# Tree-ancestor masked attention over 96 heads of 512 nodes

A Trainium2 kernel in Tile, and a series of changes to it. Each change is traced through the code, then its result is given.

The kernel treats the 96 heads as 48 pairs and the pairs as 12 groups of eight heads. `transpose` turns keys and queries on TensorE into `kqps` in PSUM and `evac` copies them on VectorE into `kqgs`. `scores1` and `scores2` add a mask-code matmul to the key-query matmul, and ScalarE takes the exponential into `ets` and `e2s`; `values` multiplies by V rows with a column of ones, and `norm` divides by that column. V reaches `vts[0]` or `vts[1]` in ten parts, copied by VectorE, ScalarE and Pool. Pool also issues most loads and stores from a list, `program`, gated by `ready`; Tile derives the waits from the traced accesses, and a tile's slot is handed on only after all accesses to it.

## The reference

~~~python
import numpy as np
def setup_inputs():
    batch, heads, seq, dim = 8, 12, 512, 64
    depth = int(np.log2(seq))
    return {
        "Q": np.random.randn(batch, heads, seq, dim).astype(np.float32),
        "K": np.random.randn(batch, heads, seq, dim).astype(np.float32),
        "V": np.random.randn(batch, heads, seq, dim).astype(np.float32),
    }
def reference(Q: np.ndarray, K: np.ndarray, V: np.ndarray) -> np.ndarray:
    batch, heads, seq, dim = Q.shape
    scale = 1.0 / np.sqrt(dim)
    mask = np.zeros((seq, seq))
    for i in range(seq):
        mask[i, i] = 1
        parent = i
        while parent > 0:
            parent = (parent - 1) // 2
            mask[i, parent] = 1
    scores = np.einsum('bhqd,bhkd->bhqk', Q, K) * scale
    scores = scores + (1 - mask) * (-1e9)
    weights = np.exp(scores - np.max(scores, axis=-1, keepdims=True))
    weights = weights / (np.sum(weights, axis=-1, keepdims=True) + 1e-10)
    return np.einsum('bhqk,bhkd->bhqd', weights, V).astype(np.float32)
import numpy as _np_drawn
_drawn = setup_inputs
def setup_inputs():
    _np_drawn.random.seed(105976188)
    return _drawn()
~~~

## The kernel

This version passes the check below.

~~~python
from contextlib import ExitStack
import numpy as np
import ml_dtypes
import concourse.bass as bass
import concourse.tile as tile
from concourse import bass_utils, mybir
from concourse._compat import with_exitstack
CODE = 2048.0
CODE_ROWS = 40
CODE_BITS = 16
NOUT = 10
BEHIND = 64
LANES = 8
COARSE = range(1, 12)
COARSE_K = range(1, 12)
BESIDE = {"K": range(3, 12), "Q": range(3, 12)}
K_BY_POOL = range(6, 12)
UNITS = (
    ("A", 0), ("B", 0), ("L", 3), ("L", 1), ("A", 3), ("B", 3),
    ("T", 0), ("T", 3), ("T", 2), ("T", 1),
    ("A", 2), ("B", 2), ("L", 0), ("L", 2), ("A", 1), ("B", 1),
)
ROWS = {"T": 0, "L": 32, "A": 64, "B": 96}
TOP = 6
TILE2 = (0, 12, 10, 2)
SELF = (2, 3, 2, 3)
ORDER = (2, 0, 3, 1)
PLACE = (1, 3, 0, 2)
def _psum_unit(u):
    return 9 * (u % 2) + u // 2
def _slot_layout(t):
    found = sorted((_psum_unit(u), ROWS[kind]) for u, (kind, s) in enumerate(UNITS) if s == t)
    return [r for _, r in found], [u for u, _ in found]
def _runs_layout(t):
    found = sorted(
        (u % 8 + 9 * (u < 8), ROWS[kind] // 32) for u, (kind, s) in enumerate(UNITS) if s == t
    )
    units, kinds = [p for p, _ in found], [k for _, k in found]
    for first in range(8):
        for x in range(-3, 4):
            for y in range(-3, 4):
                blocks = [first, first + y, first + x, first + x + y]
                if min(blocks) >= 0 and max(blocks) < 8 and [b % 4 for b in blocks] == kinds:
                    return units, (first, x, y)
    raise AssertionError(kinds)
def _nodes(u0):
    return np.concatenate(
        [4 * (ROWS[kind] + np.arange(32)) + t for kind, t in UNITS[u0:u0 + 4]]
    )
def _path(n):
    return [1.0 if c == "1" else -1.0 for c in bin(n + 1)[3:]]
def _mask_codes():
    k1 = np.zeros((64, 128), np.float32)
    q1 = np.zeros((64, 4, 128), np.float32)
    k2 = np.zeros((64, 128), np.float32)
    q2 = np.zeros((64, 4, 128), np.float32)
    for c, node in enumerate(_nodes(TOP)):
        path = _path(node)
        assert len(path) <= 7
        k1[:len(path), c] = np.array(path) * CODE
        k1[7, c] = -len(path) * CODE
    def bits(place):
        return np.array([1.0 if place >> n & 1 else -1.0 for n in range(5)])
    for c in range(128):
        block, place = divmod(c, 32)
        row = 5 * (block // 2)
        k2[row:row + 5, c] = bits(place) * CODE
        k2[10 + block, c] = CODE
    for t in range(4):
        for p in range(128):
            node = 4 * p + t
            path = _path(node)[:7]
            q1[:len(path), PLACE[t], p] = path
            q1[7, PLACE[t], p] = 1.0
            if p < 32:
                continue
            up = [node]
            while up[-1] > 0:
                up.append((up[-1] - 1) // 2)
            q2[10:14, PLACE[t], p] = -7.0
            tile_nodes = _nodes(TILE2[SELF[t] if p < 64 else t])
            found = [divmod(c, 32) for c in range(128) if tile_nodes[c] in up]
            assert len({block // 2 for block, _ in found}) == len(found)
            for block, place in found:
                row = 5 * (block // 2)
                q2[row:row + 5, PLACE[t], p] = bits(place)
                q2[10 + block, PLACE[t], p] = -5.0
    return np.concatenate([k1, q1.reshape(64, -1), k2, q2.reshape(64, -1)], axis=1)
EYE = ((0, 1, 2), (2, 3, 2), (6, -2, -1), (0, 3, 2), (1, 2, 1))
def _eye_twice():
    return np.concatenate([np.eye(128, dtype=np.float32)] * 2, axis=1)
@with_exitstack
def kernel_body(
    ctx: ExitStack,
    tc: tile.TileContext,
    Q: bass.AP,
    K: bass.AP,
    V: bass.AP,
    out: bass.AP,
):
    nc = tc.nc
    B, H, S, D = Q.shape
    P = nc.NUM_PARTITIONS
    assert S == 512 and D == 64 and P == 128 and (B * H) % 4 == 0
    scale = float(1.0 / np.sqrt(D))
    NH = B * H
    NQ = NH // 4
    NP = 2 * NQ
    KB, VB = 8, 16
    GP = KB // 2
    assert NH % VB == 0
    fp32 = mybir.dt.float32
    bf16 = mybir.dt.bfloat16
    AF = mybir.ActivationFunctionType
    ALU = mybir.AluOpType
    Qr = Q.rearrange("b h (p t) d -> p (b h) (t d)", t=4)
    Kr = K.rearrange("b h (p t) d -> p (b h) (t d)", t=4)
    Vr = V.rearrange("b h (p t) d -> p (b h) (t d)", t=4)
    Qc = Q.rearrange("b h (p s) d -> (b h p) (s d)", s=16)
    Kc = K.rearrange("b h (p s) d -> (b h p) (s d)", s=16)
    Or = out.rearrange("b h (p t) d -> p (b h) (t d)", t=4)
    perm_dram = nc.inline_tensor(_eye_twice().astype(ml_dtypes.bfloat16), name="tree_eye")
    code_dram = nc.inline_tensor(
        _mask_codes()[0:CODE_BITS].astype(ml_dtypes.bfloat16), name="tree_codes"
    )
    ctx.enter_context(tc.manual_schedule())
    consts = ctx.enter_context(tc.tile_pool(name="consts", bufs=1))
    loads = ctx.enter_context(tc.tile_pool(name="loads", bufs=3))
    beside = ctx.enter_context(tc.tile_pool(name="beside", bufs=2))
    vloads = ctx.enter_context(tc.tile_pool(name="vloads", bufs=3))
    work = ctx.enter_context(tc.tile_pool(name="work", bufs=2))
    etpool = ctx.enter_context(tc.tile_pool(name="etpool", bufs=3))
    small = ctx.enter_context(tc.tile_pool(name="small", bufs=4))
    opool = ctx.enter_context(tc.tile_pool(name="opool", bufs=NOUT))
    olast = ctx.enter_context(tc.tile_pool(name="olast", bufs=GP))
    psS = ctx.enter_context(tc.tile_pool(name="psS", bufs=1, space=bass.MemoryType.PSUM))
    psT = ctx.enter_context(tc.tile_pool(name="psT", bufs=1, space=bass.MemoryType.PSUM))
    psO = ctx.enter_context(tc.tile_pool(name="psO", bufs=1, space=bass.MemoryType.PSUM))
    ptile = consts.tile([P, 256], bf16)
    codes = consts.tile([P, 1280], bf16)
    qcoarse = consts.tile([P, 2, 4, 4, 32], bf16)
    mixed = consts.tile([P, 2, 4, 8, 4], bf16)
    first = {}
    for name, src in (("K", Kr), ("Q", Qr)):
        first[name] = olast.tile([P, 2, 4, D], fp32, name="ol")
    def first_load(eng, name, src):
        eng.dma_start(
            out=first[name][:, :, :, :].rearrange("p h t d -> p h (t d)"), in_=src[:, 0:2, :]
        )
    first_load(nc.sync, "K", Kr)
    nc.scalar.dma_start(out=ptile[:, :], in_=perm_dram.ap())
    first_load(nc.scalar, "Q", Qr)
    nc.vector.memset(codes[0:64, :], 0.0)
    nc.sync.dma_start(out=codes[0:CODE_BITS, :], in_=code_dram.ap())
    eye = ptile[:, 0:256]
    def eye_blocks(first, x, y, eye=eye):
        return bass.AP(
            eye.tensor, eye.offset + 32 * first,
            [list(eye.ap[0]), [32 * x, 2], [32 * y, 2], [1, 32]],
        )
    runs = [
        (units, eye_blocks(*blocks, mixed[:, :, :, :, :].rearrange("p n k r h -> p (n k r h)")))
        for units, blocks in map(_runs_layout, range(4))
    ]
    qperm, *perms = [eye_blocks(*e) for e in EYE]
    k1code = codes[:, 0:128]
    q1code = codes[:, 128:640]
    k2code = codes[:, 640:768]
    q2code = codes[:, 768:1280]
    idle = consts.tile([P, 512], bf16)
    nc.vector.memset(idle[:, :], 0.0)
    warm = small.tile([P, 1], fp32, name="warm")
    nc.vector.memset(warm[:, :], 0.0)
    nc.scalar.activation(out=warm[:, :], in_=warm[:, :], func=AF.Exp, scale=scale)
    nc.scalar.copy(out=codes[64:64 + CODE_ROWS, :], in_=codes[0:CODE_ROWS, :])
    NV = 2
    NE = 3
    vts, e2s = [], []
    for n in range(NE):
        e2_n = consts.tile([P, 2, 4, 128], bf16, name=f"e2_{n}")
        nc.vector.memset(e2_n[:, :, :, 0:32], 0.0)
        e2s.append(e2_n)
    for n in range(NV):
        vt_n = consts.tile([P, VB, 5, D + 2], bf16, name=f"vt{n}")
        nc.vector.memset(vt_n[:, :, :, D:D + 1], 1.0)
        vts.append(vt_n)
    def head(i, a):
        g, x = divmod(i, GP)
        return KB * g + GP * a + x if g in COARSE else 2 * i + a
    def eye_order():
        for n in range(2):
            src = eye[:, 0:128].rearrange("p (h k r) -> p k r h", h=4, k=4)
            nc.gpsimd.tensor_copy(out=mixed[:, n, :, :, :], in_=src)
    def code_order(rows):
        for n, code in enumerate((q1code, q2code)):
            src = code[rows:rows + CODE_ROWS, :].rearrange("r (t p x) -> r x t p", t=4, x=4)
            nc.gpsimd.tensor_copy(out=qcoarse[rows:rows + CODE_ROWS, n, :, :, :], in_=src)
    qsts, ksts, vsts = {}, {}, {}
    issued = {(name, h) for name in ("kst", "qst") for h in (0, 1)}
    qTs, kTs, kqps, obs, ets, ofs = {}, {}, {}, {}, {}, {}
    def load(kept, pool, name, size, src, h0, n):
        b = h0 // size
        issued.update((name, h) for h in range(h0, h0 + n))
        if b not in kept:
            kept[b] = pool.tile([P, size, 4, D], bf16, name=name)
        return nc.gpsimd.dma_start(
            out=kept[b][:, h0 % size:h0 % size + n, :, :].rearrange("p h t d -> p h (t d)"),
            in_=src[:, h0:h0 + n, :],
        )
    def load_coarse(kept, name, src, h0, n):
        assert n == KB
        issued.update((name, h) for h in range(h0, h0 + n))
        to = kept[h0 // KB] = loads.tile([P, 2, 16, D], bf16, name=name)
        return nc.gpsimd.dma_start(
            out=to[:, :, :, :].rearrange("p g s d -> p g (s d)"),
            in_=src[32 * h0:32 * (h0 + n), :].rearrange("(g r) c -> r g c", g=2),
        )
    def load_k(h0, n):
        if h0 // KB in COARSE_K:
            return load_coarse(ksts, "kst", Kc, h0, n)
        return load(ksts, loads, "kst", KB, Kr, h0, n)
    def load_q(h0, n):
        if h0 // KB in COARSE:
            return load_coarse(qsts, "qst", Qc, h0, n)
        return load(qsts, loads, "qst", KB, Qr, h0, n)
    def load_v(h0, n):
        return load(vsts, vloads, "vst", VB, Vr, h0, n)
    def spread(copy, o, part, h0, h1):
        vt, vst = vts[o % NV][:, :, :, :], vsts[o][:, :, :, :]
        assert all(("vst", VB * o + h) in issued for h in range(h0, h1))
        vt, vst = vt.bitcast(mybir.dt.uint32), vst.bitcast(mybir.dt.uint32)
        w = D // 2
        if part < 4:
            first, slot, step = ((2, 0, 3), (2, 2, -1), (1, 3, -3), (1, 1, 1))[part]
            src = vst[32:64, h0:h1, slot, :]
            src = bass.AP(
                src.tensor, src.offset, [list(src.ap[0]), list(src.ap[1]), [step * w, 2], [1, w]]
            )
            dst = vt[32 * part:32 * part + 32, h0:h1, first:first + 3:2, 0:w]
        elif part < 6:
            r = part - 4
            src = vst[64:128, h0:h1, r:3 + r:2, :]
            dst = vt[64 * r:64 * r + 64, h0:h1, 1 + r:4 + r:2, 0:w]
        else:
            j = part - 6
            src = vst[0:32, h0:h1, UNITS[TOP + j][1], :]
            dst = vt[32 * j:32 * j + 32, h0:h1, 0, 0:w]
        return copy(out=dst, in_=src)
    def spread_top(o, h0=0, h1=VB):
        for part in range(6, 10):
            spread(nc.gpsimd.tensor_copy, o, part, h0, h1)
        for part in ((), (4, 5), (4, 5), (4, 5, 2))[min(o, 3)]:
            spread(nc.gpsimd.tensor_copy, o, part, h0, h1)
    besides = {}
    def lay_beside(copy, name, g):
        kept = (ksts if name == "K" else qsts)[g]
        to = besides[name, g] = beside.tile([P, GP, 4, 2, D], bf16, name=f"{name}beside")
        dst = to[:, :, :, :, :].bitcast(mybir.dt.uint32)
        src = kept[:, :, :, :].bitcast(mybir.dt.uint32)
        if g not in COARSE:
            src = src.rearrange("p (x a) t w -> p x t a w", a=2)
        elif name == "Q" or g in COARSE_K:
            src = src.rearrange("p a s w -> p s a w")
        else:
            src = src.rearrange("p (a x) t w -> p (x t) a w", a=2)
        if g in COARSE:
            dst = dst.rearrange("p x t a w -> p (x t) a w")
        copy(out=dst, in_=src)
    def lay_q(g):
        lay_beside(nc.gpsimd.tensor_copy, "Q", g)
    def lay_early(g):
        lay_beside(nc.gpsimd.tensor_copy, "K", g)
    halves_of, every = [slice(64 * a, 64 * a + 64) for a in range(2)], slice(0, P)
    def turned(name, g, t, both, single):
        if g in BESIDE[name]:
            return [(every, both(besides[name, g]).rearrange("p a d -> p (a d)"))]
        return [(halves_of[a], single(a)) for a in range(2)]
    def transpose_one(dst, rows, units, src, perm):
        step = units[1] - units[0]
        if units[2] - units[1] == step:
            dst = dst[rows, units[0]:units[3] + 1:step, :]
        else:
            gap = units[2] - units[0]
            dst = dst[rows, units[0]:units[0] + 2 * gap, :].rearrange(
                "p (x y) c -> p x y c", x=2
            )[:, :, 0:2, :]
        nc.tensor.transpose(out=dst, in_=src, identity=perm)
    def transpose_keys(i, kqp, half):
        g, x = divmod(i, GP)
        assert all(("kst", head(i, a)) in issued for a in range(2))
        for t in range(4):
            for rows, src in turned(
                "K", g, t, lambda b: b[:, x, t, :, :], lambda a: ksts[g][:, head(i, a) % KB, t, :]
            ):
                transpose_one(kqp[:, half, :, :], rows, _slot_layout(t)[1], src, perms[t])
    def transpose_rows(i, x):
        g = i // GP
        for half in range(2):
            j = 2 * x + half
            for t, (units, perm) in enumerate(runs):
                for rows, src in turned(
                    "K", g, t, lambda b: b[:, j, t, :, :], lambda a: ksts[g][:, a, 4 * j + t, :]
                ):
                    dst = kqps[i][rows, half, units[0], :]
                    dst = bass.AP(
                        dst.tensor, dst.offset,
                        [list(dst.ap[0])] + [[32 * (u - units[0]), 2] for u in units[2:0:-1]] + [[1, 32]],
                    )
                    nc.tensor.transpose(out=dst, in_=src, identity=perm)
    def transpose_coarse(i):
        g, x = divmod(i, GP)
        kqps[i] = kqps[i - 1] if x == 3 else psT.tile([P, 2, 32, 32], bf16, name="kqp")
        if x < 2 and g in COARSE_K:
            assert all(("kst", h) in issued for h in range(KB * g, KB * g + KB))
            return transpose_rows(i, x)
        if x < 2:
            for half in range(2):
                transpose_keys(GP * g + 2 * x + half, kqps[i], half)
            return
        assert all(("qst", h) in issued for h in range(KB * g, KB * g + KB))
        for half in range(2):
            for y, t in enumerate(ORDER):
                four = 2 * x - 4 + half
                for rows, src in turned(
                    "Q", g, t, lambda b: b[:, four, t, :, :], lambda a: qsts[g][:, a, 4 * four + t, :]
                ):
                    u = 16 * half + y
                    dst = kqps[i][rows, x - 2, u:u + 13:4, :]
                    nc.tensor.transpose(out=dst, in_=src, identity=eye[:, 0:128])
    def transpose(i, halves=(0, 1)):
        g = i // GP
        if g in COARSE:
            return transpose_coarse(i)
        if 0 in halves:
            kqps[i] = psT.tile([P, 2, 32, 32], bf16, name="kqp")
            transpose_keys(i, kqps[i], 0)
        assert all(("qst", h) in issued for h in (2 * i, 2 * i + 1))
        for y, t in enumerate(ORDER if 1 in halves else ()):
            for rows, src in turned(
                "Q", g, t, lambda b: b[:, i % GP, t, :, :], lambda a: qsts[g][:, 2 * i % KB + a, t, :]
            ):
                units = [2 * y, 2 * y + 1, 2 * y + 9, 2 * y + 10]
                transpose_one(kqps[i][:, 1, :, :], rows, units, src, qperm)
    kqgs = {}
    def key_columns(i):
        whole = kqgs[i // GP][:, 0, :, :, :].rearrange("p x u c -> p (x u c)")
        return whole.rearrange("p (n j) -> p n j", j=16)
    def evac(i):
        g, x = divmod(i, GP)
        if x == 0 and g in COARSE_K:
            kqgs[g] = work.tile([P, 2, GP, 16, 32], bf16, name="kq")
        elif x == 0:
            kqgs[g] = work.tile([P, GP, 2, 16, 32], bf16, name="kq")
        if g in COARSE_K:
            dst = kqgs[g][:, 1, 2 * (x % 2):2 * (x % 2) + 2, :, :]
        elif g in COARSE:
            dst = kqgs[g][:, 2 * (x % 2):2 * (x % 2) + 2, x // 2, :, :]
        else:
            dst = kqgs[g][:, x, :, :, :]
        if g in COARSE and x >= 2:
            dst = kqgs[g][:, 1, :, :, :].rearrange("p k u c -> p (k u c)")
            src = kqps[i][:, :, :, :].rearrange("p k u c -> p (k u c)")
            return nc.vector.tensor_copy(out=dst, in_=src) if x == 3 else None
        if g in COARSE_K:
            src = kqps[i][:, :, 9, :]
            src = bass.AP(
                src.tensor, src.offset,
                [list(src.ap[0]), [-9 * 32, 2], [4, 64], [1024, 2], [1, 4]],
            )
            dst = key_columns(i)[:, :, 8 * x:8 * x + 8].rearrange("p (g n) (j h) -> p g n j h", g=2, j=2)
            return nc.vector.tensor_copy(out=dst, in_=src)
        src = kqps[i][:, :, 0:18, :]
        src = bass.AP(
            src.tensor, src.offset,
            [list(src.ap[0]), [1024, 2], [32, 8], [9 * 32, 2], [1, 32]],
        )
        nc.vector.tensor_copy(
            out=dst.rearrange("p k (x y) c -> p k x y c", y=2), in_=src
        )
    def keys(i, a, u):
        g, x = divmod(i, GP)
        if g in COARSE_K:
            whole = kqgs[g][64 * a:64 * a + 64, 0, :, :, :].rearrange("p x u c -> p (x u c)")
            return whole[:, 128 * u + x:128 * (u + 4):GP]
        return kqgs[g][64 * a:64 * a + 64, x, 0, u:u + 4, :].rearrange("p u c -> p (u c)")
    def columns(g, whole, lo, hi):
        whole = whole.rearrange("p (x c) -> p x c", x=4)
        if g in COARSE:
            return whole[:, :, lo // 4:hi // 4]
        return whole.rearrange("p x c -> p (x c)")[:, lo:hi]
    def queries(i, a, lo, hi):
        g, x = divmod(i, GP)
        rows = slice(64 * a, 64 * a + 64)
        if g in COARSE:
            every_four = kqgs[g][rows, 1, :, :, :] if g in COARSE_K else kqgs[g][rows, :, 1, :, :]
            return every_four[:, :, 4 * x:4 * x + 4, :].rearrange("p x t c -> p x (t c)")[
                :, :, lo // 4:hi // 4
            ]
        return kqgs[g][rows, x, 1, :, :].rearrange("p u c -> p (u c)")[:, lo:hi]
    def query_codes(i, a, n, lo, hi):
        g = i // GP
        rows = slice(64 * a, 64 * a + CODE_ROWS)
        if g in COARSE:
            whole = qcoarse[rows, n, :, :, :].rearrange("p x t c -> p (x t c)")
        else:
            whole = (q1code, q2code)[n][rows, :]
        return columns(g, whole, lo, hi)
    def scores1(i):
        g = i // GP
        sp = psS.tile([P, 2, 512], fp32, name="s1")
        for a in range(2):
            nc.tensor.matmul(
                out=columns(g, sp[:, a, :], 0, 512), lhsT=k1code[64 * a:64 * a + CODE_ROWS, :],
                rhs=query_codes(i, a, 0, 0, 512), start=True, stop=False,
            )
        for a in range(2):
            nc.tensor.matmul(
                out=columns(g, sp[:, a, :], 0, 512), lhsT=keys(i, a, TOP),
                rhs=queries(i, a, 0, 512), start=False, stop=True,
            )
        et = etpool.tile([P, 2, 4, 128], bf16, name="e1")
        if g in COARSE:
            dst = et[:, :, :, :].rearrange("p a t (c x) -> p a (t c) x", x=4)
            src = sp[:, :, :].rearrange("p a (x c) -> p a c x", x=4)
        else:
            dst = et[:, :, :, :].rearrange("p a t c -> p (a t c)")
            src = sp[:, :, :].rearrange("p a c -> p (a c)")
        nc.scalar.activation(out=dst, in_=src, func=AF.Exp, scale=scale)
        ets[i] = et
    def scores2(i):
        g = i // GP
        sp = psS.tile([P, 2, 4, 128], fp32, name="s2")
        flat = sp[:, :, :, :].rearrange("p a t c -> p a (t c)")
        for a in range(2):
            nc.tensor.matmul(
                out=columns(g, flat[:, a, :], 32, 512), lhsT=k2code[64 * a:64 * a + CODE_ROWS, :],
                rhs=query_codes(i, a, 1, 32, 512), start=True, stop=False,
            )
        for t, lo, hi in ((2, 32, 192), (0, 192, 256), (3, 288, 448), (1, 448, 512)):
            for a in range(2):
                nc.tensor.matmul(
                    out=columns(g, flat[:, a, :], lo, hi), lhsT=keys(i, a, TILE2[t]),
                    rhs=queries(i, a, lo, hi), start=False, stop=t == 1,
                )
        dst, src = e2s[i % NE][:, :, :, 32:128], sp[:, :, :, 32:128]
        if g in COARSE:
            src = sp[:, :, :, :].rearrange("p a x (t c) -> p a t c x", t=4)[:, :, :, 8:32, :]
            pieces = [
                (dst[:, a, :, :].rearrange("p t (c x) -> p t c x", x=4), src[:, a, :, :, :])
                for a in range(2)
            ]
        else:
            pieces = [
                (dst.rearrange("p a t c -> p (a t) c"), src.rearrange("p a t c -> p (a t) c"))
            ]
        for dst, src in pieces:
            nc.scalar.activation(out=dst, in_=src, func=AF.Exp, scale=scale)
    def values(i):
        if i < NP - 1:
            obs[i] = ob = psO.tile([P, 2, 512], fp32, name="ob")
        else:
            obs[i] = ob = psS.tile([P, 2, 512], fp32, name="s1")
        e1, e2, vt = ets[i], e2s[i % NE], vts[(2 * i // VB) % NV]
        def product(e, a, t, tile_v, lo=0, hi=128, **flags):
            nc.tensor.matmul(
                out=ob[lo:hi, a, 65 * t:65 * t + 65],
                lhsT=e[:, a, PLACE[t], lo:hi],
                rhs=vt[:, head(i, a) % VB, tile_v, 0:D + 1],
                **flags,
            )
        def halves(a):
            for t in (0, 1):
                product(e2, a, t, 1 + SELF[t], 0, 64, start=False, stop=t == 1)
                product(e2, a, t, 1 + t, 64, 128, start=False, stop=t == 1)
        for a in range(2):
            for t in range(4):
                product(e1, a, t, 0, start=t == 0, stop=False)
            for t in (2, 3):
                product(e2, a, t, 1 + t, start=False, stop=False)
            if i == NP - 1:
                halves(a)
        if i < NP - 1:
            for a in range(2):
                halves(a)
    def norm(i):
        g = i // GP
        if i >= NP - GP:
            ofs[i] = olast.tile([P, 2, 4, D], fp32, name="ol")
        elif i % GP == 0:
            ofs[g] = opool.tile([P, KB, 4, D], fp32, name="of")
        o4 = obs[i][:, :, 0:260].rearrange("p a (t c) -> p a t c", c=D + 1)
        rec = small.tile([P, 2, 4, 1], fp32, name="rec")
        first, last = head(i, 0) % KB, head(i, 1) % KB
        for a, n in ((0, 2),) if i < NP - 1 else ((0, 1), (1, 1)):
            nc.vector.reciprocal(out=rec[:, a:a + n, :, :], in_=o4[:, a:a + n, :, D:D + 1])
            if i >= NP - GP:
                dst = ofs[i][:, a:a + n, :, :]
            elif n == 2:
                dst = ofs[g][:, first:last + 1:last - first, :, :]
            nc.vector.tensor_tensor(
                out=dst,
                in0=o4[:, a:a + n, :, 0:D],
                in1=rec[:, a:a + n, :, :].to_broadcast([P, n, 4, D]),
                op=ALU.mult,
            )
    def store(eng, g):
        return eng.dma_start(
            out=Or[:, KB * g:KB * g + KB, :],
            in_=ofs[g][:, :, :, :].rearrange("p h t d -> p h (t d)"),
        )
    def store_pair(eng, i, a=0, n=2):
        h0, h1 = head(i, 0), head(i, 1)
        heads = slice(h0, h1 + 1, h1 - h0) if n == 2 else slice(head(i, a), head(i, a) + 1)
        return eng.dma_start(
            out=Or[:, heads, :],
            in_=ofs[i][:, a:a + n, :, :].rearrange("p h t d -> p h (t d)"),
        )
    def pool_program():
        K_BEFORE = {
            6: (load_k, 8 * KB, KB), 10: (spread_top, 5, 0, KB), 11: (store, nc.gpsimd, 5),
        }
        Q_BEFORE = {
            3: (load_k, 5 * KB, KB), 4: (load_k, 6 * KB, KB), 5: (spread_top, 3, 0, KB), 6: (spread_top, 3, KB, VB),
            9: (spread_top, 4, KB, VB), 10: (spread_top, 5, KB, VB),
        }
        ops = [
            (load_k, 2, 2), (load_q, 2, 2), (load_v, 0, 8), (load_k, 4, 4),
            (load_q, 4, 2), (load_q, 6, 2), (load_k, 8, 8), (load_q, 8, 8), (eye_order,),
            (load_v, 8, 8), (code_order, 0), (code_order, 64),
            (load_k, 16, 8), (load_q, 16, 8), (load_v, 16, 8),
            (load_k, 24, 8), (load_q, 24, 8), (load_v, 24, 8),
            (load_k, 32, 8), (spread_top, 0, KB, VB), (spread_top, 1, 0, KB),
            (load_v, 32, 8), (load_q, 32, 8), (load_k, 40, 8),
            (spread_top, 1, KB, VB),
        ]
        stored = 0
        for h in range(40, NH, KB):
            if h == 40:
                ops += [(load_v, h, KB), (load_q, h, KB)]
            else:
                ops += [(load_k, h, KB), (load_q, h, KB)]
            if h + KB < NH:
                ops.append((load_v, h + KB, KB))
            if h % VB == KB:
                ops.append((spread_top, h // VB, 0, KB))
            elif h >= 48:
                ops.append((spread_top, h // VB - 1, KB, VB))
            while KB * stored + KB + BEHIND <= h + KB:
                ops.append((store, nc.gpsimd, stored))
                stored += 1
        ops.append((spread_top, NH // VB - 1, KB, VB))
        ops += [(store, nc.gpsimd, q) for q in range(stored, NH // KB - 1)]
        ops += [(store_pair, nc.gpsimd, i) for i in (NP - 4, NP - 3)]
        for g in BESIDE["Q"]:
            if g in Q_BEFORE:
                ops.insert(ops.index(Q_BEFORE[g]), (lay_q, g))
                continue
            at = ops.index((load_q, KB * g, KB)) + 1
            behind = 0
            while behind < LANES:
                behind += {load_k: 1, load_q: 1, load_v: 1, store: 2, store_pair: 1}.get(ops[at][0], 0)
                at += 1
            ops.insert(at, (lay_q, g))
        for g in K_BY_POOL:
            before = K_BEFORE.get(g, (lay_q, g))
            ops.insert(ops.index(before), (lay_early, g))
        return ops
    def ready(op, i):
        f, args = op[0], op[1:]
        if f in (load_k, load_q):
            g = args[0] // KB - 3
            name = "K" if f is load_k else "Q"
            return (name, g) in besides if g in BESIDE[name] else done >= GP * (g + 1)
        if f in (code_order, eye_order):
            return True
        if f in (lay_q, lay_early):
            return done >= GP * (args[0] - 1)
        if f is load_v:
            return 2 * i >= args[0] + args[1] - 3 * VB
        if f is spread_top:
            return 2 * i >= VB * (args[0] + 1 - NV)
        if f is store_pair:
            return i > args[1]
        return i >= GP * (args[1] + 1)
    BY_VECTOR = {
        0: [(0, 0, 0, 8), (0, 7, 0, 8), (0, 2, 0, 8), (0, 6, 0, 8), (0, 9, 0, 4), (0, 3, 0, 8), (0, 8, 4, 8)],
        1: [(0, 4, 4, 8)],
        2: [(0, 1, 4, 8)],
        3: [(0, 4, 8, 16), (0, 5, 8, 16)],
        4: [(0, 3, 8, 16), (0, 0, 8, 16)],
        7: [(1, 1, 0, 8), (1, 3, 0, 8)],
        8: [(1, 0, 0, 8)],
        11: [(1, 1, 8, 16), (1, 3, 8, 16)],
        12: [(1, 0, 8, 16)],
        13: [(2, 2, 0, 8)],
        14: [(2, 3, 0, 8)],
        15: [(2, 0, 0, 8)],
        17: [(2, 2, 8, 16)],
        18: [(2, 3, 8, 16)],
        19: [(2, 0, 8, 16)],
    }
    BY_SCALAR = {
        0: [(0, 8, 0, 4), (0, 1, 0, 4), (0, 4, 0, 4), (0, 5, 0, 8)],
        2: [(0, 9, 4, 8)],
        4: [(0, 1, 8, 16), (0, 2, 8, 16)],
        8: [(1, 2, 0, 8)],
        12: [(1, 2, 8, 16)],
        15: [(2, 1, 0, 8)],
        18: [(2, 1, 8, 16)],
    }
    STEADY_VECTOR = {0: 0, 1: 1, 3: 3}
    STEADY_SCALAR = {}
    def spread_by(copy, table, steady, i):
        todo = list(table.get(i, []))
        for lead, h0 in ((4, 0), (0, 8)):
            o, j = divmod(i + lead, 8)
            if o >= 3 and o < NH // VB and j in steady:
                todo.append((o, steady[j], h0, h0 + 8))
        for args in todo:
            spread(copy, *args)
    program = pool_program()
    def pool(i):
        while program and ready(program[0], i):
            op = program.pop(0)
            op[0](*op[1:])
    def spin(name, n):
        pool, shape = (psS, [P, 2, 512]) if name == "s1" else (psO, [P, 2, 512])
        tile = pool.tile(shape, fp32, name=name)
        for _ in range(n):
            nc.tensor.matmul(
                out=tile[:, 0, :], lhsT=idle[:, 0:128], rhs=idle[:, :], start=True, stop=True
            )
    def lay_k(i):
        for g in BESIDE["K"]:
            if g not in K_BY_POOL and i == K_TURN.get(g, GP * g - 7):
                lay_beside(nc.vector.tensor_copy, "K", g)
    spin("s1", 9)
    for kept, name, src in ((ksts, "kst", "K"), (qsts, "qst", "Q")):
        kept[0] = loads.tile([P, KB, 4, D], bf16, name=name)
        nc.vector.tensor_copy(out=kept[0][:, 0:2, :, :], in_=first[src][:, :, :, :])
    TWICE = (9,)
    K_TURN = {3: 7, 4: 10, 5: 14}
    FIRST = ['XKSQ', 'SXXXKXQDVAT', 'SVATT', 'SVTT', 'STV', 'STVD']
    done = 1
    pool(-1)
    transpose(0)
    evac(0)
    valued = False
    for i in range(NP + 1):
        steps = FIRST[i] if i < len(FIRST) else "STVT" if i in TWICE else "SVT" if i == 8 else "STV"
        for n, step in enumerate(steps):
            if step == "S" and i < NP:
                scores1(i)
                scores2(i)
            if step == "V" and i >= 1:
                values(i - 1)
                norm(i - 1)
                valued = True
            if step == "T" and done < NP:
                transpose(done)
                evac(done)
                done += 1
                if "T" not in steps[n + 1:]:
                    lay_k(i)
            if step == "K":
                transpose(done, (0,))
            if step == "Q":
                transpose(done, (1,))
                evac(done)
                done += 1
            if step == "X":
                spin("s1" if valued else "ob", 2)
            if step == "D":
                spread_by(nc.vector.tensor_copy, BY_VECTOR, STEADY_VECTOR, i)
            if step == "A":
                spread_by(nc.scalar.copy, BY_SCALAR, STEADY_SCALAR, i)
        if "D" not in steps:
            spread_by(nc.vector.tensor_copy, BY_VECTOR, STEADY_VECTOR, i)
        if "A" not in steps:
            spread_by(nc.scalar.copy, BY_SCALAR, STEADY_SCALAR, i)
        if "T" not in steps:
            lay_k(i)
        pool(i)
        if i == NP - 1:
            store_pair(nc.sync, NP - 2)
    assert not program
    store_pair(nc.sync, NP - 1, 0, 1)
    store_pair(nc.scalar, NP - 1, 1, 1)
_INS = ['Q', 'K', 'V']
_OUTS = [((8, 12, 512, 64), 'float32')]
def kernel(**inputs):
    import numpy as _np
    import concourse.bacc as _bacc
    import concourse.tile as _tile
    from concourse import mybir as _mybir
    from concourse.bass_utils import run_bass_kernel_spmd as _run
    nc = _bacc.Bacc("TRN2", target_bir_lowering=False, num_devices=1)
    arrays, args = {}, []
    for name in _INS:
        a = _np.ascontiguousarray(inputs[name])
        if a.dtype.kind in "iu":
            a = a.astype(_np.int64)
        arrays[f"in_{name}_dram"] = a
        args.append(nc.dram_tensor(f"in_{name}_dram", a.shape, _mybir.dt.from_np(a.dtype), kind="ExternalInput").ap())
    for i, (shape, dtype) in enumerate(_OUTS):
        dt = _mybir.dt.from_np(_np.dtype(dtype))
        args.append(nc.dram_tensor(f"out_{i}_dram", shape, dt, kind="ExternalOutput").ap())
    with _tile.TileContext(nc) as tc:
        kernel_body(tc, *args)
    r = _run(nc, [arrays], core_ids=[0])
    got = tuple(r.results[0][f"out_{i}_dram"] for i in range(len(_OUTS)))
    return got[0]
~~~

## The check

Each version is built for the chip and then run in the instruction-level simulator with its race detector on. The run must end, and the outputs must be finite and agree with the reference within bounds. A version can fail by a data race (a PSUM bank conflict among them), a semaphore race, a deadlock, NaN or inf, wrong values, a read of memory that it has not written, or a refusal by the build. The simulator fills memory that was never written with NaN and refuses most reads of bytes that still belong to an earlier tile. Tile gives a tile its slot at its first write; tiles of one tag take their slots in the order in which the code first writes them, while other ready work may be reordered; a deadlock over slots is found when the kernel is built.

## Change 1, to the kernel above

~~~diff
--- before.py
+++ after.py
@@ -289,18 +289,16 @@
         g, x = divmod(i, GP)
         assert all(("kst", head(i, a)) in issued for a in range(2))
         for t in range(4):
-            for rows, src in turned(
-                "K", g, t, lambda b: b[:, x, t, :, :], lambda a: ksts[g][:, head(i, a) % KB, t, :]
-            ):
+            for a, rows in enumerate(halves_of):
+                src = ksts[g][:, head(i, a) % KB, t, :]
                 transpose_one(kqp[:, half, :, :], rows, _slot_layout(t)[1], src, perms[t])
     def transpose_rows(i, x):
         g = i // GP
         for half in range(2):
             j = 2 * x + half
             for t, (units, perm) in enumerate(runs):
-                for rows, src in turned(
-                    "K", g, t, lambda b: b[:, j, t, :, :], lambda a: ksts[g][:, a, 4 * j + t, :]
-                ):
+                for a, rows in enumerate(halves_of):
+                    src = ksts[g][:, a, 4 * j + t, :]
                     dst = kqps[i][rows, half, units[0], :]
                     dst = bass.AP(
                         dst.tensor, dst.offset,
~~~

Key transposes now read each head's half directly from `ksts` with two half-row transposes in every group, while the key copies in `besides` are still made. Two things are to be checked: whether each `ksts[g]` keeps its `loads` slot until its last transpose without a circular wait on `load_k`, and whether the half transposes fill `kqps` in the layout `evac` expects.

`ready` lets a K load out once `("K", g)` is in `besides`, and this can come before the transposes that read the slot. The load of heads 72 to 79 is emitted in `pool(16)`, with `done` at 22, behind `lay_early(6)`. It takes the slot of `ksts[6]`, whose last reader is `transpose(25)` in turn 20. Ahead of that transpose come scores up to 20 and values up to 18; their Pool inputs, `lay_q(5)`, `spread_top` of block 2 and the load of `ksts[6]`, all stand before the waiting load in `program`. The loads at 48, 56 and 88 wait for transposes 13, 17 and 33, again with the matching inputs ahead. Pool waits and no circle closes.

`besides["K", g][p, j, t, a, :]` was a copy of `ksts[g][p, a, 4 * j + t, :]`, so output row 64a + d was element d of the four heads in half a of the group. Each half transpose puts these values into `halves_of[a]` with the same blocks and `perm`. Both halves precede `evac`, which reads 128 rows, and by the Trainium skill's PSUM page a 2-byte transpose overwrites and never accumulates.

Verdict: it passes the check.

Result: the version passed the check.

## Change 2, to the kernel above

~~~diff
--- before.py
+++ after.py
@@ -298,9 +298,8 @@
         for half in range(2):
             j = 2 * x + half
             for t, (units, perm) in enumerate(runs):
-                for rows, src in turned(
-                    "K", g, t, lambda b: b[:, j, t, :, :], lambda a: ksts[g][:, a, 4 * j + t, :]
-                ):
+                for a, rows in enumerate(halves_of):
+                    src = ksts[g][:, a, 4 * j + t, :]
                     dst = kqps[i][rows, half, units[0], :]
                     dst = bass.AP(
                         dst.tensor, dst.offset,
@@ -630,57 +629,55 @@
             nc.tensor.matmul(
                 out=tile[:, 0, :], lhsT=idle[:, 0:128], rhs=idle[:, :], start=True, stop=True
             )
-    def lay_k(i):
-        for g in BESIDE["K"]:
-            if g not in K_BY_POOL and i == K_TURN.get(g, GP * g - 7):
-                lay_beside(nc.vector.tensor_copy, "K", g)
     spin("s1", 9)
     for kept, name, src in ((ksts, "kst", "K"), (qsts, "qst", "Q")):
         kept[0] = loads.tile([P, KB, 4, D], bf16, name=name)
         nc.vector.tensor_copy(out=kept[0][:, 0:2, :, :], in_=first[src][:, :, :, :])
-    TWICE = (9,)
-    K_TURN = {3: 7, 4: 10, 5: 14}
-    FIRST = ['XKSQ', 'SXXXKXQDVAT', 'SVATT', 'SVTT', 'STV', 'STVD']
-    done = 1
+    EARLY = "X K S Q S X6 K X Q D0 V A0 T D1 A1 S V A2 T T D2 S V T T D3 A3 S T V D4 A4 S T V D5"
+    TURNS = {7: 'S T L3 V', 8: 'S V T', 9: 'S T V T', 10: 'S T L4 V', 14: 'S T L5 V'}
+    done, scored, valued = 1, 0, 0
     pool(-1)
     transpose(0)
     evac(0)
-    valued = False
-    for i in range(NP + 1):
-        steps = FIRST[i] if i < len(FIRST) else "STVT" if i in TWICE else "SVT" if i == 8 else "STV"
-        for n, step in enumerate(steps):
-            if step == "S" and i < NP:
-                scores1(i)
-                scores2(i)
-            if step == "V" and i >= 1:
-                values(i - 1)
-                norm(i - 1)
-                valued = True
-            if step == "T" and done < NP:
-                transpose(done)
-                evac(done)
-                done += 1
-                if "T" not in steps[n + 1:]:
-                    lay_k(i)
-            if step == "K":
-                transpose(done, (0,))
-            if step == "Q":
-                transpose(done, (1,))
-                evac(done)
-                done += 1
-            if step == "X":
-                spin("s1" if valued else "ob", 2)
-            if step == "D":
-                spread_by(nc.vector.tensor_copy, BY_VECTOR, STEADY_VECTOR, i)
-            if step == "A":
-                spread_by(nc.scalar.copy, BY_SCALAR, STEADY_SCALAR, i)
-        if "D" not in steps:
-            spread_by(nc.vector.tensor_copy, BY_VECTOR, STEADY_VECTOR, i)
-        if "A" not in steps:
-            spread_by(nc.scalar.copy, BY_SCALAR, STEADY_SCALAR, i)
-        if "T" not in steps:
-            lay_k(i)
-        pool(i)
+    def step(token):
+        nonlocal done, scored, valued
+        kind, n = token[0], token[1:]
+        if kind == "S" and scored < NP:
+            scores1(scored)
+            scores2(scored)
+            scored += 1
+        if kind == "V" and valued < NP:
+            values(valued)
+            norm(valued)
+            valued += 1
+        if kind in "TK" and done < NP:
+            transpose(done, (0, 1) if kind == "T" else (0,))
+        if kind == "Q":
+            transpose(done, (1,))
+        if kind in "TQ" and done < NP:
+            evac(done)
+            done += 1
+        if kind == "X":
+            spin("s1" if valued else "ob", int(n or 2))
+        if kind == "D":
+            for args in BY_VECTOR.get(int(n), []):
+                spread(nc.vector.tensor_copy, *args)
+        if kind == "A":
+            for args in BY_SCALAR.get(int(n), []):
+                spread(nc.scalar.copy, *args)
+        if kind == "L":
+            lay_beside(nc.vector.tensor_copy, "K", int(n))
+    for token in EARLY.split():
+        step(token)
+        if token[0] in "STVQ":
+            pool(valued)
+    for i in range(scored, NP + 1):
+        turn = "S T V" if i not in TURNS else TURNS[i]
+        for token in turn.split():
+            step(token)
+        spread_by(nc.vector.tensor_copy, BY_VECTOR, STEADY_VECTOR, i)
+        spread_by(nc.scalar.copy, BY_SCALAR, STEADY_SCALAR, i)
+        pool(valued)
         if i == NP - 1:
             store_pair(nc.sync, NP - 2)
     assert not program
~~~

Coarse key transposes read `ksts` in halves, and the main loop becomes a token schedule, `EARLY` and `TURNS`, with its own counters. Two things are to be checked: whether `ksts[g]` keeps its slot until `transpose_rows` has read it although `load_k` is gated on `besides`, and whether every piece of `vts[0]` that `values(0)` reads is written before it in `EARLY`.

A slot is handed on only after every access to its tile, transposes included. The load of heads 48 to 55 is emitted in `pool(8)`, after `L3` of turn 7, with `done` at 13. It waits for `transpose(13)` in turn 9, and the work before that, `scores1(9)` and `scores2(9)`, uses `kqgs[2]`, already filled. The slot is kept and Pool's wait ends.

The first `V` stands in "Q D0 V A0" and calls `values(0)`, which reads heads 0 and 1. For these heads `D0` writes parts 0, 2, 3, 6, 7 and 9; its entry `(0, 8, 4, 8)` starts at head 4. Parts 8, 1, 4 and 5 are in `BY_SCALAR[0]`, and `A0` comes after the `V`. Pool's `(spread_top, 0, KB, VB)` covers heads 8 to 15.

The first product reads `vt[:, 0, 0, 0:65]`. Part 8 is partitions 64 to 95 of that slice, where only the ones column has been written. Traced in this order, the copies of `A0` wait for the matmul, which therefore multiplies unwritten bytes of `vt0`.

Verdict: it reads memory that it has not written, or goes out of bounds.

Result: the version read memory that it had not written, or went out of bounds.

~~~text
RuntimeError: Attempt to read data for sbuf tensor vt0_116 (id: 17) accessed memory that's partially uninitialized
~~~

## Change 3, to the kernel above

~~~diff
--- before.py
+++ after.py
@@ -630,57 +630,55 @@
             nc.tensor.matmul(
                 out=tile[:, 0, :], lhsT=idle[:, 0:128], rhs=idle[:, :], start=True, stop=True
             )
-    def lay_k(i):
-        for g in BESIDE["K"]:
-            if g not in K_BY_POOL and i == K_TURN.get(g, GP * g - 7):
-                lay_beside(nc.vector.tensor_copy, "K", g)
     spin("s1", 9)
     for kept, name, src in ((ksts, "kst", "K"), (qsts, "qst", "Q")):
         kept[0] = loads.tile([P, KB, 4, D], bf16, name=name)
         nc.vector.tensor_copy(out=kept[0][:, 0:2, :, :], in_=first[src][:, :, :, :])
-    TWICE = (9,)
-    K_TURN = {3: 7, 4: 10, 5: 14}
-    FIRST = ['XKSQ', 'SXXXKXQDVAT', 'SVATT', 'SVTT', 'STV', 'STVD']
-    done = 1
+    EARLY = "X K S Q D0 A0 S X6 K X Q D1 V A1 T S V A2 T T D2 S V T T D3 A3 S T V D4 A4 S T V D5"
+    TURNS = {7: 'S T L3 V', 8: 'S V T', 9: 'S T V T', 10: 'S T L4 V', 14: 'S T L5 V'}
+    done, scored, valued = 1, 0, 0
     pool(-1)
     transpose(0)
     evac(0)
-    valued = False
-    for i in range(NP + 1):
-        steps = FIRST[i] if i < len(FIRST) else "STVT" if i in TWICE else "SVT" if i == 8 else "STV"
-        for n, step in enumerate(steps):
-            if step == "S" and i < NP:
-                scores1(i)
-                scores2(i)
-            if step == "V" and i >= 1:
-                values(i - 1)
-                norm(i - 1)
-                valued = True
-            if step == "T" and done < NP:
-                transpose(done)
-                evac(done)
-                done += 1
-                if "T" not in steps[n + 1:]:
-                    lay_k(i)
-            if step == "K":
-                transpose(done, (0,))
-            if step == "Q":
-                transpose(done, (1,))
-                evac(done)
-                done += 1
-            if step == "X":
-                spin("s1" if valued else "ob", 2)
-            if step == "D":
-                spread_by(nc.vector.tensor_copy, BY_VECTOR, STEADY_VECTOR, i)
-            if step == "A":
-                spread_by(nc.scalar.copy, BY_SCALAR, STEADY_SCALAR, i)
-        if "D" not in steps:
-            spread_by(nc.vector.tensor_copy, BY_VECTOR, STEADY_VECTOR, i)
-        if "A" not in steps:
-            spread_by(nc.scalar.copy, BY_SCALAR, STEADY_SCALAR, i)
-        if "T" not in steps:
-            lay_k(i)
-        pool(i)
+    def step(token):
+        nonlocal done, scored, valued
+        kind, n = token[0], token[1:]
+        if kind == "S" and scored < NP:
+            scores1(scored)
+            scores2(scored)
+            scored += 1
+        if kind == "V" and valued < NP:
+            values(valued)
+            norm(valued)
+            valued += 1
+        if kind in "TK" and done < NP:
+            transpose(done, (0, 1) if kind == "T" else (0,))
+        if kind == "Q":
+            transpose(done, (1,))
+        if kind in "TQ" and done < NP:
+            evac(done)
+            done += 1
+        if kind == "X":
+            spin("s1" if valued else "ob", int(n or 2))
+        if kind == "D":
+            for args in BY_VECTOR.get(int(n), []):
+                spread(nc.vector.tensor_copy, *args)
+        if kind == "A":
+            for args in BY_SCALAR.get(int(n), []):
+                spread(nc.scalar.copy, *args)
+        if kind == "L":
+            lay_beside(nc.vector.tensor_copy, "K", int(n))
+    for token in EARLY.split():
+        step(token)
+        if token[0] in "STVQ":
+            pool(valued)
+    for i in range(scored, NP + 1):
+        turn = "S T V" if i not in TURNS else TURNS[i]
+        for token in turn.split():
+            step(token)
+        spread_by(nc.vector.tensor_copy, BY_VECTOR, STEADY_VECTOR, i)
+        spread_by(nc.scalar.copy, BY_SCALAR, STEADY_SCALAR, i)
+        pool(valued)
         if i == NP - 1:
             store_pair(nc.sync, NP - 2)
     assert not program
~~~

The per-turn step strings and the `lay_k` helper are replaced by a token schedule, `EARLY` and `TURNS`, driven by the counters `done`, `scored` and `valued`. Two things are to be checked: whether `EARLY` writes every `vts[0]` piece before the `values` call that reads it, and whether `pool(valued)`, now also called between tokens, releases each Pool operation only after the instructions its gate stands for.

`D0` and `A0` stand before the second `S`. For heads 0 to 3 `D0` gives parts 0, 2, 3, 6, 7 and 9, and `A0` gives 8, 1, 4 and 5: all ten, before the first two `V` tokens. Heads 4 to 7 still need part 4 from `D1`, part 9 from `A2` and part 1 from `D2`, and all three precede the third `V`. For `values(4)`, heads 8 and 12, parts 0 to 5 come from `D3`, `D4` and `A4`, which precede the fifth `V`; `A3` has no entry. Parts 6 to 9 come from `(spread_top, 0, KB, VB)`, let out when `done` reaches 8, after the third `V`.

`valued` is raised after `values` and `norm` are traced, so `pool(valued)` sees exactly the finished pairs. `spread_top` of block 2 asks for 2i >= 16, that is eight `values` calls, all those reading block 0 in `vts[0]`. A store of group q asks for 4(q + 1) calls. `done` rises only after `evac`, so `done >= GP * (g + 1)` still means that group g is transposed. The `load_v` gate for heads 48 to 55 opens at `valued` 4, before `D4` and `A4` read `vsts[0]`, but that load stands behind the K load of heads 40 to 47, which asks for `done` at 12, so those copies are traced first.

Verdict: it passes the check.

Result: the version passed the check.

## Change 4, on top of change 3

~~~diff
--- before.py
+++ after.py
@@ -246,6 +246,9 @@
             src = vst[0:32, h0:h1, UNITS[TOP + j][1], :]
             dst = vt[32 * j:32 * j + 32, h0:h1, 0, 0:w]
         return copy(out=dst, in_=src)
+    def low_nodes(h0, h1):
+        for part in range(6, 10):
+            spread(nc.gpsimd.tensor_copy, 0, part, h0, h1)
     def spread_top(o, h0=0, h1=VB):
         for part in range(6, 10):
             spread(nc.gpsimd.tensor_copy, o, part, h0, h1)
@@ -526,7 +529,7 @@
         ops = [
             (load_k, 2, 2), (load_q, 2, 2), (load_v, 0, 8), (load_k, 4, 4),
             (load_q, 4, 2), (load_q, 6, 2), (load_k, 8, 8), (load_q, 8, 8), (eye_order,),
-            (load_v, 8, 8), (code_order, 0), (code_order, 64),
+            (load_v, 8, 8), (low_nodes, 0, 8), (code_order, 0), (code_order, 64),
             (load_k, 16, 8), (load_q, 16, 8), (load_v, 16, 8),
             (load_k, 24, 8), (load_q, 24, 8), (load_v, 24, 8),
             (load_k, 32, 8), (spread_top, 0, KB, VB), (spread_top, 1, 0, KB),
@@ -571,7 +574,7 @@
             g = args[0] // KB - 3
             name = "K" if f is load_k else "Q"
             return (name, g) in besides if g in BESIDE[name] else done >= GP * (g + 1)
-        if f in (code_order, eye_order):
+        if f in (code_order, eye_order, low_nodes):
             return True
         if f in (lay_q, lay_early):
             return done >= GP * (args[0] - 1)
@@ -583,10 +586,9 @@
             return i > args[1]
         return i >= GP * (args[1] + 1)
     BY_VECTOR = {
-        0: [(0, 0, 0, 8), (0, 7, 0, 8), (0, 2, 0, 8), (0, 6, 0, 8), (0, 9, 0, 4), (0, 3, 0, 8), (0, 8, 4, 8)],
-        1: [(0, 4, 4, 8)],
-        2: [(0, 1, 4, 8)],
-        3: [(0, 4, 8, 16), (0, 5, 8, 16)],
+ 0: [(0, 0, 0, 8), (0, 2, 0, 8), (0, 3, 0, 8)],
+ 1: [(0, 1, 0, 8), (0, 4, 0, 8)],
+ 3: [(0, 4, 8, 16), (0, 5, 8, 16)],
         4: [(0, 3, 8, 16), (0, 0, 8, 16)],
         7: [(1, 1, 0, 8), (1, 3, 0, 8)],
         8: [(1, 0, 0, 8)],
@@ -598,16 +600,15 @@
         17: [(2, 2, 8, 16)],
         18: [(2, 3, 8, 16)],
         19: [(2, 0, 8, 16)],
-    }
+}
     BY_SCALAR = {
-        0: [(0, 8, 0, 4), (0, 1, 0, 4), (0, 4, 0, 4), (0, 5, 0, 8)],
-        2: [(0, 9, 4, 8)],
-        4: [(0, 1, 8, 16), (0, 2, 8, 16)],
+ 0: [(0, 5, 0, 8)],
+ 4: [(0, 1, 8, 16), (0, 2, 8, 16)],
         8: [(1, 2, 0, 8)],
         12: [(1, 2, 8, 16)],
         15: [(2, 1, 0, 8)],
         18: [(2, 1, 8, 16)],
-    }
+}
     STEADY_VECTOR = {0: 0, 1: 1, 3: 3}
     STEADY_SCALAR = {}
     def spread_by(copy, table, steady, i):
@@ -634,7 +635,7 @@
     for kept, name, src in ((ksts, "kst", "K"), (qsts, "qst", "Q")):
         kept[0] = loads.tile([P, KB, 4, D], bf16, name=name)
         nc.vector.tensor_copy(out=kept[0][:, 0:2, :, :], in_=first[src][:, :, :, :])
-    EARLY = "X K S Q D0 A0 S X6 K X Q D1 V A1 T S V A2 T T D2 S V T T D3 A3 S T V D4 A4 S T V D5"
+    EARLY = "X K S Q D0 S A0 X4 T D1 S V T S V T V T S V T T D3 A3 S T V D4 A4 S T V "
     TURNS = {7: 'S T L3 V', 8: 'S V T', 9: 'S T V T', 10: 'S T L4 V', 14: 'S T L5 V'}
     done, scored, valued = 1, 0, 0
     pool(-1)
~~~

Some early V copies move to Pool through `low_nodes`, the remaining copy tables are regrouped, and `EARLY` is reordered. Two things are to be checked: whether `evac` has filled all key and query columns of `kqgs[g]` before that group's first `scores1` and `scores2`, and whether the `vts[0]` pieces for heads 8 to 15 are written before `values(4)` reads them.

For a coarse group `evac` fills `kqgs[g]` in three copies: x = 0 and x = 1 each write half of the key columns, x = 2 returns `None`, and x = 3 writes the whole query part `kqgs[g][:, 1, :, :, :]`. So `scores1(4)` needs `evac(7)`, that is `done` at 8. In the new `EARLY`, `Q` brings `done` to 2, and the four `T` tokens before the fifth `S` bring it to 6. That `S` calls `scores1(4)`. Its `keys` columns are there from `evac(4)` and `evac(5)`, but `rhs=queries(i, a, 0, 512)` reads the query part of `kqgs[1]`. Transposes 6 and 7 are the "T T" after this `S` and its `V`, so the matmul reads bytes of `kq` that have not been written.

Heads 8 to 15 hold a second fault. `values(4)` is the fifth `V`, and it stands before `D4 A4`, which write parts 0 to 3 of those heads. It is met later, because `values(4)` consumes `ets[4]`, the exponential of the very scores whose query read has already failed.

Verdict: it reads memory that it has not written, or goes out of bounds.

Result: the version read memory that it had not written, or went out of bounds.

~~~text
RuntimeError: Attempt to read data for sbuf tensor kq_396 (id: 37) accessed memory that's uninitialized
~~~

## Change 5, on top of change 1

~~~diff
--- before.py
+++ after.py
@@ -10,11 +10,9 @@
 CODE_BITS = 16
 NOUT = 10
 BEHIND = 64
-LANES = 8
 COARSE = range(1, 12)
 COARSE_K = range(1, 12)
-BESIDE = {"K": range(3, 12), "Q": range(3, 12)}
-K_BY_POOL = range(6, 12)
+LOADED = 5
 UNITS = (
     ("A", 0), ("B", 0), ("L", 3), ("L", 1), ("A", 3), ("B", 3),
     ("T", 0), ("T", 3), ("T", 2), ("T", 1),
@@ -251,30 +249,7 @@
             spread(nc.gpsimd.tensor_copy, o, part, h0, h1)
         for part in ((), (4, 5), (4, 5), (4, 5, 2))[min(o, 3)]:
             spread(nc.gpsimd.tensor_copy, o, part, h0, h1)
-    besides = {}
-    def lay_beside(copy, name, g):
-        kept = (ksts if name == "K" else qsts)[g]
-        to = besides[name, g] = beside.tile([P, GP, 4, 2, D], bf16, name=f"{name}beside")
-        dst = to[:, :, :, :, :].bitcast(mybir.dt.uint32)
-        src = kept[:, :, :, :].bitcast(mybir.dt.uint32)
-        if g not in COARSE:
-            src = src.rearrange("p (x a) t w -> p x t a w", a=2)
-        elif name == "Q" or g in COARSE_K:
-            src = src.rearrange("p a s w -> p s a w")
-        else:
-            src = src.rearrange("p (a x) t w -> p (x t) a w", a=2)
-        if g in COARSE:
-            dst = dst.rearrange("p x t a w -> p (x t) a w")
-        copy(out=dst, in_=src)
-    def lay_q(g):
-        lay_beside(nc.gpsimd.tensor_copy, "Q", g)
-    def lay_early(g):
-        lay_beside(nc.gpsimd.tensor_copy, "K", g)
-    halves_of, every = [slice(64 * a, 64 * a + 64) for a in range(2)], slice(0, P)
-    def turned(name, g, t, both, single):
-        if g in BESIDE[name]:
-            return [(every, both(besides[name, g]).rearrange("p a d -> p (a d)"))]
-        return [(halves_of[a], single(a)) for a in range(2)]
+    halves_of = [slice(64 * a, 64 * a + 64) for a in range(2)]
     def transpose_one(dst, rows, units, src, perm):
         step = units[1] - units[0]
         if units[2] - units[1] == step:
@@ -319,9 +294,8 @@
         for half in range(2):
             for y, t in enumerate(ORDER):
                 four = 2 * x - 4 + half
-                for rows, src in turned(
-                    "Q", g, t, lambda b: b[:, four, t, :, :], lambda a: qsts[g][:, a, 4 * four + t, :]
-                ):
+                for a, rows in enumerate(halves_of):
+                    src = qsts[g][:, a, 4 * four + t, :]
                     u = 16 * half + y
                     dst = kqps[i][rows, x - 2, u:u + 13:4, :]
                     nc.tensor.transpose(out=dst, in_=src, identity=eye[:, 0:128])
@@ -334,9 +308,8 @@
             transpose_keys(i, kqps[i], 0)
         assert all(("qst", h) in issued for h in (2 * i, 2 * i + 1))
         for y, t in enumerate(ORDER if 1 in halves else ()):
-            for rows, src in turned(
-                "Q", g, t, lambda b: b[:, i % GP, t, :, :], lambda a: qsts[g][:, 2 * i % KB + a, t, :]
-            ):
+            for a, rows in enumerate(halves_of):
+                src = qsts[g][:, 2 * i % KB + a, t, :]
                 units = [2 * y, 2 * y + 1, 2 * y + 9, 2 * y + 10]
                 transpose_one(kqps[i][:, 1, :, :], rows, units, src, qperm)
     kqgs = {}
@@ -514,13 +487,6 @@
             in_=ofs[i][:, a:a + n, :, :].rearrange("p h t d -> p h (t d)"),
         )
     def pool_program():
-        K_BEFORE = {
-            6: (load_k, 8 * KB, KB), 10: (spread_top, 5, 0, KB), 11: (store, nc.gpsimd, 5),
-        }
-        Q_BEFORE = {
-            3: (load_k, 5 * KB, KB), 4: (load_k, 6 * KB, KB), 5: (spread_top, 3, 0, KB), 6: (spread_top, 3, KB, VB),
-            9: (spread_top, 4, KB, VB), 10: (spread_top, 5, KB, VB),
-        }
         ops = [
             (load_k, 2, 2), (load_q, 2, 2), (load_v, 0, 8), (load_k, 4, 4),
             (load_q, 4, 2), (load_q, 6, 2), (load_k, 8, 8), (load_q, 8, 8), (eye_order,),
@@ -549,30 +515,13 @@
         ops.append((spread_top, NH // VB - 1, KB, VB))
         ops += [(store, nc.gpsimd, q) for q in range(stored, NH // KB - 1)]
         ops += [(store_pair, nc.gpsimd, i) for i in (NP - 4, NP - 3)]
-        for g in BESIDE["Q"]:
-            if g in Q_BEFORE:
-                ops.insert(ops.index(Q_BEFORE[g]), (lay_q, g))
-                continue
-            at = ops.index((load_q, KB * g, KB)) + 1
-            behind = 0
-            while behind < LANES:
-                behind += {load_k: 1, load_q: 1, load_v: 1, store: 2, store_pair: 1}.get(ops[at][0], 0)
-                at += 1
-            ops.insert(at, (lay_q, g))
-        for g in K_BY_POOL:
-            before = K_BEFORE.get(g, (lay_q, g))
-            ops.insert(ops.index(before), (lay_early, g))
         return ops
     def ready(op, i):
         f, args = op[0], op[1:]
         if f in (load_k, load_q):
-            g = args[0] // KB - 3
-            name = "K" if f is load_k else "Q"
-            return (name, g) in besides if g in BESIDE[name] else done >= GP * (g + 1)
+            return done >= GP * (args[0] // KB - LOADED + 1)
         if f in (code_order, eye_order):
             return True
-        if f in (lay_q, lay_early):
-            return done >= GP * (args[0] - 1)
         if f is load_v:
             return 2 * i >= args[0] + args[1] - 3 * VB
         if f is spread_top:
@@ -628,16 +577,11 @@
             nc.tensor.matmul(
                 out=tile[:, 0, :], lhsT=idle[:, 0:128], rhs=idle[:, :], start=True, stop=True
             )
-    def lay_k(i):
-        for g in BESIDE["K"]:
-            if g not in K_BY_POOL and i == K_TURN.get(g, GP * g - 7):
-                lay_beside(nc.vector.tensor_copy, "K", g)
     spin("s1", 9)
     for kept, name, src in ((ksts, "kst", "K"), (qsts, "qst", "Q")):
         kept[0] = loads.tile([P, KB, 4, D], bf16, name=name)
         nc.vector.tensor_copy(out=kept[0][:, 0:2, :, :], in_=first[src][:, :, :, :])
     TWICE = (9,)
-    K_TURN = {3: 7, 4: 10, 5: 14}
     FIRST = ['XKSQ', 'SXXXKXQDVAT', 'SVATT', 'SVTT', 'STV', 'STVD']
     done = 1
     pool(-1)
@@ -645,7 +589,7 @@
     evac(0)
     valued = False
     for i in range(NP + 1):
-        steps = FIRST[i] if i < len(FIRST) else "STVT" if i in TWICE else "SVT" if i == 8 else "STV"
+        steps = FIRST[i] if i < len(FIRST) else "SVTT" if i in TWICE else "SVT"
         for n, step in enumerate(steps):
             if step == "S" and i < NP:
                 scores1(i)
@@ -658,8 +602,6 @@
                 transpose(done)
                 evac(done)
                 done += 1
-                if "T" not in steps[n + 1:]:
-                    lay_k(i)
             if step == "K":
                 transpose(done, (0,))
             if step == "Q":
@@ -676,8 +618,6 @@
             spread_by(nc.vector.tensor_copy, BY_VECTOR, STEADY_VECTOR, i)
         if "A" not in steps:
             spread_by(nc.scalar.copy, BY_SCALAR, STEADY_SCALAR, i)
-        if "T" not in steps:
-            lay_k(i)
         pool(i)
         if i == NP - 1:
             store_pair(nc.sync, NP - 2)
~~~

The `besides` copies go, queries are transposed in halves from `qsts`, loads are gated by `LOADED` = 5, and later turns run "SVT". Two things are to be checked: whether loads emitted that early into the three-slot `loads` pool can wait for slots without blocking Pool work the transposes need, and whether each group's `evac` calls still precede its first `scores1`.

The gate is now `done` >= 4(G - 4) for group G, while three slots mean that group G takes the slot of group G - 3. `pool(8)`, with `done` at 13, emits the loads of groups 6 and 7. The last, of `qsts[7]`, waits for `transpose(19)`, which reads `qsts[4]` in turn 14. Before it come values up to 13, from `vts[1]`; the `spread_top` entries of block 1 and the loads of group 4 stand ahead in `program`. In general, for g >= 3, loads of group g + 3 wait at most for `transpose(4g + 3)` in turn 4g - 2, where values stop at 4g - 3. Those belong to groups up to g - 1; their `spread_top` entries and the loads of groups up to g stand ahead. For g = 0, 1, 2 the last transposes are 3, 7 and 11, with values at most 6. The values from 4 on come before transpose 11 alone, and `(spread_top, 0, KB, VB)`, which they need, stands ahead of the loads of group 5. No circle forms.

`scores1(4g)` needs `evac(4g + 3)`, so `done` >= 4g + 4 after turn 4g - 1. It is 8 after turn 3 and 12 after turn 7; "SVTT" makes it 15 after turn 9, and from turn 10 it is i + 6 until it reaches `NP` = 48, giving 4g + 5, or 48 = 4g + 4 for g = 11. In group 0 `done` exceeds i before each `S`.

Verdict: it passes the check.

Result: the version passed the check.

## Change 6, on top of change 5

~~~diff
--- before.py
+++ after.py
@@ -123,8 +123,7 @@
     )
     ctx.enter_context(tc.manual_schedule())
     consts = ctx.enter_context(tc.tile_pool(name="consts", bufs=1))
-    loads = ctx.enter_context(tc.tile_pool(name="loads", bufs=3))
-    beside = ctx.enter_context(tc.tile_pool(name="beside", bufs=2))
+    loads = ctx.enter_context(tc.tile_pool(name="loads", bufs=LOADED))
     vloads = ctx.enter_context(tc.tile_pool(name="vloads", bufs=3))
     work = ctx.enter_context(tc.tile_pool(name="work", bufs=2))
     etpool = ctx.enter_context(tc.tile_pool(name="etpool", bufs=3))
@@ -545,16 +544,15 @@
         17: [(2, 2, 8, 16)],
         18: [(2, 3, 8, 16)],
         19: [(2, 0, 8, 16)],
-    }
+}
     BY_SCALAR = {
-        0: [(0, 8, 0, 4), (0, 1, 0, 4), (0, 4, 0, 4), (0, 5, 0, 8)],
-        2: [(0, 9, 4, 8)],
-        4: [(0, 1, 8, 16), (0, 2, 8, 16)],
+ 0: [(0, 5, 0, 8)],
+ 4: [(0, 1, 8, 16), (0, 2, 8, 16)],
         8: [(1, 2, 0, 8)],
         12: [(1, 2, 8, 16)],
         15: [(2, 1, 0, 8)],
         18: [(2, 1, 8, 16)],
-    }
+}
     STEADY_VECTOR = {0: 0, 1: 1, 3: 3}
     STEADY_SCALAR = {}
     def spread_by(copy, table, steady, i):
~~~

The `loads` pool grows to `LOADED` buffers, the unused `beside` pool is removed, and four early copies are dropped from `BY_SCALAR`. Two things are to be checked: whether SBUF has room for five slots of both `kst` and `qst` beside the other pools, and whether `BY_VECTOR`, `BY_SCALAR` and `spread_top` together still write every `vts[0]` piece that `values` reads for heads 0 to 7.

One `kst` or `qst` slot is 8 · 4 · 64 bf16 values, 4,096 bytes per partition. Five slots of two tags take 40,960 bytes. The first kernel's two `loads` tags with three slots and two `beside` tags with two slots, also 4,096 bytes each, take 24,576 + 16,384 = 40,960 bytes. The pools fit.

For heads 0 to 3 of block 0, `BY_VECTOR[0]` writes parts 0, 2, 3, 6, 7 and 9, and `BY_SCALAR[0]` now writes part 5. Parts 8, 1 and 4 are listed only from head 4 up: `(0, 8, 4, 8)`, `(0, 1, 4, 8)` and `(0, 4, 4, 8)`, then parts 1 and 4 for heads 8 to 15. Pool's `(spread_top, 0, KB, VB)` starts at head 8, and the steady copies start at block 3.

`values(0)` in turn 1 reads heads 0 and 1. Its first product takes `vt[:, 0, 0, 0:65]`; partitions 64 to 95 of it are part 8, where only the ones column is written. The matmul reads unwritten bytes of `vt0`. Part 9 of heads 4 to 7 is missing too, but is first read by `values(2)`, later.

Verdict: it reads memory that it has not written, or goes out of bounds.

Result: the version read memory that it had not written, or went out of bounds.

~~~text
RuntimeError: Attempt to read data for sbuf tensor vt0_113 (id: 17) accessed memory that's partially uninitialized
~~~
